# A change to a kernel

A Trainium2 kernel in Tile. Each change is traced through the code before it is run; then its result is given, and at the end why.

## The inputs

From the reference program:

~~~python
D_MODEL = 1024
BATCH = 1
SEQ = 512
DEPTH = 2
N_EVEN = (DEPTH + 1) // 2
N_ODD = DEPTH // 2
HEAD_DIM = 64
D_CONV_A = D_MODEL // 2
N_FOX_HEADS = (D_MODEL // 2) // HEAD_DIM
D_FOX = N_FOX_HEADS * HEAD_DIM
SHORT_CONV_WIDTH = 3
CONFORMER_CONV_WIDTH = 31
BLOCK_Q = 128
_FF_RAW = -(-8 * D_MODEL // 3)
D_FF = -(-_FF_RAW // 256) * 256
RMS_EPS = 1e-6
LN_EPS = 1e-5
OFF_GB = 0
OFF_GC = OFF_GB + D_CONV_A
OFF_XA = OFF_GC + D_CONV_A
OFF_Q = OFF_XA + D_CONV_A
OFF_K = OFF_Q + D_FOX
OFF_V = OFF_K + D_FOX
OFF_F = OFF_V + D_FOX
D_IN_EVEN = OFF_F + N_FOX_HEADS
kernel_name = "hybrid_shortconv_fox_conformer_swiglu"
_drawn_inputs = setup_inputs
def setup_inputs(seed: int = 0) -> dict:
    key = jax.random.key(seed)
    ks = jax.random.split(key, 20)
    f32 = jnp.float32
    nrm = lambda k, shape, s: (jax.random.normal(k, shape, f32) * s)
    gain = lambda k, shape: 1.0 + 0.05 * jax.random.normal(k, shape, f32)
    return {
        "x": jax.random.normal(ks[0], (BATCH, SEQ, D_MODEL), f32),
        "norm_mix_pre": gain(ks[1], (DEPTH, D_MODEL)),
        "norm_mix_post": gain(ks[2], (DEPTH, D_MODEL)),
        "norm_ffn_pre": gain(ks[3], (DEPTH, D_MODEL)),
        "norm_ffn_post": gain(ks[4], (DEPTH, D_MODEL)),
        "w_in": nrm(ks[5], (N_EVEN, D_MODEL, D_IN_EVEN), D_MODEL ** -0.5),
        "b_forget": 1.0 + 3.0 * jax.random.uniform(ks[6], (N_EVEN, N_FOX_HEADS), f32),
        "w_short_conv": nrm(ks[7], (N_EVEN, SHORT_CONV_WIDTH, D_CONV_A), SHORT_CONV_WIDTH ** -0.5),
        "w_out": nrm(ks[8], (N_EVEN, D_CONV_A + D_FOX, D_MODEL), (D_CONV_A + D_FOX) ** -0.5),
        "w_pw1": nrm(ks[9], (N_ODD, D_MODEL, 2 * D_MODEL), D_MODEL ** -0.5),
        "b_pw1": nrm(ks[10], (N_ODD, 2 * D_MODEL), 0.02),
        "w_dw": nrm(ks[11], (N_ODD, CONFORMER_CONV_WIDTH, D_MODEL), CONFORMER_CONV_WIDTH ** -0.5),
        "b_dw": nrm(ks[12], (N_ODD, D_MODEL), 0.02),
        "ln_g": gain(ks[13], (N_ODD, D_MODEL)),
        "ln_b": nrm(ks[14], (N_ODD, D_MODEL), 0.02),
        "w_pw2": nrm(ks[15], (N_ODD, D_MODEL, D_MODEL), D_MODEL ** -0.5),
        "b_pw2": nrm(ks[16], (N_ODD, D_MODEL), 0.02),
        "w_ffn_in": nrm(ks[17], (DEPTH, D_MODEL, 2 * D_FF), D_MODEL ** -0.5),
        "w_ffn_out": nrm(ks[18], (DEPTH, D_FF, D_MODEL), D_FF ** -0.5),
    }
def setup_inputs(seed=0):
    import zlib
    import numpy as np
    out = dict(_drawn_inputs(seed))
    spreads = {}
    factors = {'b_pw1': 4.777, 'ln_b': 5.17, 'b_pw2': 3.138}
    for name, (base, spread) in spreads.items():
        noise = np.random.default_rng([zlib.crc32(name.encode()), seed]).standard_normal(out[name].shape)
        drawn = base * np.exp(spread * noise) if base else spread * noise
        out[name] = __import__('jax').numpy.asarray(drawn.astype(out[name].dtype))
    for name, factor in factors.items():
        out[name] = (out[name] * factor).astype(out[name].dtype)
    return out
~~~

## The kernel

This version passes the check below.

~~~python
import numpy as np
import concourse.bass as bass
import concourse.tile as tile
from concourse import mybir
from concourse.masks import make_identity
F32 = mybir.dt.float32
FR = mybir.dt.float32r
I32 = mybir.dt.int32
AF = mybir.ActivationFunctionType
ALU = mybir.AluOpType
AX = mybir.AxisListType
P = 128
T = 512
D = 1024
NK = D // P
NF = 22
HALF = NF // 2
TB = T // P
HT = T // 2
NH = 8
HD = 64
TAPS = 31
PE_TAPS = (14, 14, 14, 14, 14, 14, 16, 24)
STAT0 = 16
STAT1 = 20
LAG = 2
LEAD = 6
FILL = 3.1
FILL_LAST = 2
MIXF0 = 1
MIXF1 = 2
MIXF2 = 1
POST0 = 5
POST1 = 15
AP0 = 3
AP1 = 7
BP0 = 2
BP1 = 6
LATE0 = 5
LATE1 = 10
MEAN0 = 14
MEAN1 = 20
NORM0 = 6
NORM1 = 16
WIDE = 5
KEPT = 6
WARM = 16
PAD = TAPS - 1
RMS_EPS = 1e-6
LN_EPS = 1e-5
NEG = -3.0e38
BANKS = {"g": 4, "s": 2, "p": 1, "o": 1}
V_MIX_PRE = 0
V_MIX_POST = V_MIX_PRE + 16
V_FFN_PRE = V_MIX_POST + 16
V_FFN_POST = V_FFN_PRE + 16
V_SC = V_FFN_POST + 16
V_PW1 = V_SC + 12
V_DW = V_PW1 + 16
V_BDW = V_DW + 8 * TAPS
V_LNG = V_BDW + 8
V_LNB = V_LNG + 8
V_PW2 = V_LNB + 8
V_BF = V_PW2 + 8
NV = V_BF + 1
def trunk(tc, x, vec, w_in, w_v, w_f, w_out, w_fi, w_fo, w_p1, w_p2, out):
    nc = tc.nc
    act = nc.scalar.activation
    tt = nc.vector.tensor_tensor
    ts = nc.vector.tensor_scalar
    stt = nc.vector.scalar_tensor_tensor
    mm = nc.tensor.matmul
    with tc.tile_pool(name="sb", bufs=1) as sb, tc.tile_pool(
        name="ps", bufs=1, space=bass.MemoryType.PSUM
    ) as pp, tc.tile_pool(name="dr", bufs=1, space=bass.MemoryType.DRAM) as dr:
        uid = [0]
        def alloc(tag, shape=(P, T), dt=F32, bufs=1):
            uid[0] += 1
            return sb.tile(list(shape), dt, name=f"{tag}_{uid[0]}", tag=tag, bufs=bufs)
        def psum(tag="g", shape=(P, T)):
            uid[0] += 1
            return pp.tile(list(shape), F32, name=f"p{tag}_{uid[0]}", tag=f"p{tag}", bufs=BANKS[tag])
        def slot(i, shape=(P, T), dt=FR):
            return alloc(f"z{i}", shape, dt)
        chunks = []
        def add(name, ap, spare=None):
            chunks.append((name, ap, spare))
        for m in range(4):
            add("in", w_in[:, m])
        for c in range(4):
            add("v", w_v[:, 2 * c : 2 * c + 2])
        for m in range(4, 20):
            add("in", w_in[:, m])
        for m in range(NK):
            add("out", w_out[:, m])
        def add_ffn(l):
            for hf in range(2):
                for i in range(HALF):
                    for s in range(2):
                        add("fi", w_fi[:, l, hf * HALF + i, s], s if (hf, i) == (0, 0) else None)
                for c in range(HALF):
                    add("fo", w_fo[:, l, hf, c])
        add_ffn(0)
        for i in range(NK):
            for s in range(2):
                add("p1", w_p1[:, i, s], s if i == 0 else None)
        for m in range(NK):
            add("p2", w_p2[:, m])
        add_ffn(1)
        split = []
        cursor = [0]
        spares = [None]
        def ensure(n, pieces=1):
            while len(split) < min(n, len(chunks)):
                name, ap, spare = chunks[len(split)]
                raw = alloc("wr", (P, D), F32, 2)
                if spare is None:
                    h = alloc("wh", (P, D), FR, 5)
                    l = alloc("wl", (P, D), FR, 5)
                else:
                    if spare == 0:
                        spares[0] = alloc("pth", (P, 2560), FR), alloc("ptl", (P, 2560), FR)
                    h, l = (t[:, spare * D : (spare + 1) * D] for t in spares[0])
                a = ap.shape[1]
                r3 = raw.rearrange("p (a b) -> p a b", a=a)
                for i in range(pieces):
                    cs = slice(i * D // pieces, (i + 1) * D // pieces)
                    ps = slice(i * a // pieces, (i + 1) * a // pieces)
                    nc.sync.dma_start(r3[:, ps], ap[:, ps])
                    act(h[:, cs], raw[:, cs], AF.Copy)
                    tt(out=l[:, cs], in0=raw[:, cs], in1=h[:, cs], op=ALU.subtract)
                split.append((name, h, l))
        def take(name, ahead=2):
            i = cursor[0]
            cursor[0] += 1
            ensure(i + 1 + ahead)
            assert split[i][0] == name, (split[i][0], name)
            return split[i][1], split[i][2]
        def blk(w, i):
            return w[0][:, i * P : (i + 1) * P], w[1][:, i * P : (i + 1) * P]
        def mm3(ps, wt, xt, first, last):
            wh, wl = wt
            xh, xl = xt
            mm(ps, wh, xh, start=first, stop=False)
            mm(ps, wh, xl, start=False, stop=False)
            mm(ps, wl, xh, start=False, stop=last)
        ident = alloc("ident", (P, P), F32)
        make_identity(nc, ident)
        ones = alloc("ones", (P, P), F32)
        nc.vector.memset(ones, 1.0)
        vecs = alloc("vecs", (P, NV), F32)
        def col(i, n=1):
            return vecs[:, i : i + n]
        class Sums:
            def __init__(self):
                self.acc = alloc("acc", bufs=2)
                self.n = [0, 0]
                self.last = [None, None]
            def room(self, hf, pool=False):
                if self.n[hf] == 0:
                    return self.acc[:, hf * HT : (hf + 1) * HT]
                return alloc("sqp" if pool else "sq", (P, HT), F32, 2)
            def put(self, hf, t, last, eng=None):
                acc = self.acc[:, hf * HT : (hf + 1) * HT]
                if last:
                    self.last[hf] = t
                elif self.n[hf]:
                    (eng or nc.gpsimd).tensor_tensor(out=acc, in0=acc, in1=t, op=ALU.add)
                self.n[hf] += 1
            def square(self, hf, src, last, eng=None, **extra):
                t = self.room(hf)
                act(t, src, AF.Square, **extra)
                self.put(hf, t, last, eng)
            def square_pool(self, hf, src, last):
                t = self.room(hf, True)
                nc.gpsimd.tensor_tensor(out=t, in0=src, in1=src, op=ALU.mult)
                self.put(hf, t, last)
            def cols(self, hf):
                ps = psum("p", (P, 2))
                acc = self.acc[:, hf * HT : (hf + 1) * HT]
                for i, a in enumerate((acc, self.last[hf])):
                    for j in range(2):
                        mm(ps[:, j : j + 1], a[:, j * P : (j + 1) * P], ones[:, 0:1],
                           start=i == j == 0, stop=i == j == 1)
                return ps
        def weave(units, inserts=()):
            todo = sorted(inserts, key=lambda x: x[0])
            n = 0
            while todo and todo[0][0] <= 0:
                todo.pop(0)[1]()
            for _ in units:
                n += 1
                while todo and todo[0][0] <= n:
                    todo.pop(0)[1]()
            for _, f in todo:
                f()
        def rsqrt_cols(sums, n, scale, eps):
            a = alloc("st_a", (P, 4), F32, 3)[:, :n]
            y = alloc("st_y", (P, 4), F32, 3)[:, :n]
            u = alloc("st_u", (P, 4), F32, 3)[:, :n]
            ts(out=a, in0=sums, scalar1=scale, scalar2=eps, op0=ALU.mult, op1=ALU.add)
            ts(out=y.bitcast(I32), in0=a.bitcast(I32), scalar1=-0.5, scalar2=float(0x5F3759DF),
               op0=ALU.mult, op1=ALU.add)
            ts(out=a, in0=a, scalar1=-0.5, scalar2=None, op0=ALU.mult)
            for _ in range(3):
                tt(out=u, in0=y, in1=y, op=ALU.mult)
                tt(out=u, in0=u, in1=a, op=ALU.mult)
                stt(out=y, in0=u, scalar=1.5, in1=y, op0=ALU.add, op1=ALU.mult)
            return y
        def spread(*cols):
            ps = psum("s")
            for j, c in enumerate(cols):
                dg = alloc("dg", (P, P), F32, 2)
                ts(out=dg, in0=ident, scalar1=c, scalar2=None, op0=ALU.mult)
                mm(ps[:, j * P : (j + 1) * P], ones, dg, start=True, stop=True)
            return ps
        def each(t, n):
            return [t[:, j : j + 1] for j in range(n)]
        def make_x(h, gcol, xh, xl, cs):
            act(xh[:, cs], h[:, cs], AF.Copy, scale=gcol)
            stt(out=xl[:, cs], in0=h[:, cs], scalar=gcol, in1=xh[:, cs], op0=ALU.mult, op1=ALU.subtract)
        h = [alloc(f"h{k}") for k in range(NK)]
        nc.sync.dma_start(h[0], x[:, 0])
        nc.scalar.dma_start(vecs, vec)
        ensure(1, 4)
        for k in range(1, NK):
            nc.sync.dma_start(h[k], x[:, k])
        wf_raw = slot(24, (P, NK * NH), F32)
        nc.scalar.dma_start(wf_raw, w_f)
        wf = slot(25, (P, NK * NH)), slot(22, (P, NK * NH))
        def x_tiles():
            return ([alloc(f"xh{k}", dt=FR) for k in range(NK)],
                    [alloc(f"xl{k}", dt=FR) for k in range(NK)])
        warm = psum("o")
        for _ in range(WARM):
            mm(warm[:, :P], ones, ones, start=True, stop=True)
        xh, xl = x_tiles()
        sums = Sums()
        for k in range(NK):
            g = col(V_MIX_PRE + k)
            ts(out=xh[k], in0=h[k], scalar1=g, scalar2=None, op0=ALU.mult)
            stt(out=xl[k], in0=h[k], scalar=g, in1=xh[k], op0=ALU.mult, op1=ALU.subtract)
            for hf in range(2):
                sums.square(hf, h[k][:, hf * HT : (hf + 1) * HT], k == NK - 1)
        act(wf[0], wf_raw, AF.Copy)
        tt(out=wf[1], in0=wf_raw, in1=wf[0], op=ALU.subtract)
        eye = alloc("eye", (P, P), FR)
        act(eye, ident, AF.Copy)
        R = alloc("R")
        rcol = alloc("rcol", (P, 4), F32)
        def stats0():
            for hf in range(2):
                nc.vector.tensor_copy(rcol[:, 2 * hf : 2 * hf + 2], rsqrt_cols(sums.cols(hf), 2, 1.0 / D, RMS_EPS))
        def stats1():
            act(R, spread(*each(rcol, 4)), AF.Copy)
        def gemm(name, done):
            w = take(name)
            ps = psum("g")
            for k in range(NK):
                mm3(ps, blk(w, k), (xh[k], xl[k]), k == 0, k == NK - 1)
                if k == NK - 1:
                    done(ps)
                yield
        xa, cv, ya, y = [None] * 4, [None] * 4, [None] * 4, [None] * 4
        def ev_xa(i, ps):
            xa[i] = slot(2 * i, dt=F32)
            tt(out=xa[i], in0=ps, in1=R, op=ALU.mult)
        def ev_gc(i, ps):
            u = slot(24 + i % 2, (P, T + PAD), F32)
            t = alloc("t", bufs=3)
            nc.gpsimd.memset(u[:, :2], 0.0)
            tt(out=t, in0=ps, in1=R, op=ALU.mult)
            tt(out=u[:, 2 : T + 2], in0=t, in1=xa[i], op=ALU.mult)
            c = alloc(f"m{i}")
            ts(out=c, in0=u[:, 0:T], scalar1=col(V_SC + 3 * i), scalar2=None, op0=ALU.mult)
            stt(out=c, in0=u[:, 1 : T + 1], scalar=col(V_SC + 3 * i + 1), in1=c, op0=ALU.mult, op1=ALU.add)
            stt(out=c, in0=u[:, 2 : T + 2], scalar=col(V_SC + 3 * i + 2), in1=c, op0=ALU.mult, op1=ALU.add)
            cv[i] = c
        def ev_gb(i, ps):
            t = alloc("t", bufs=3)
            tt(out=t, in0=ps, in1=R, op=ALU.mult)
            tt(out=t, in0=t, in1=cv[i], op=ALU.mult)
            yh, yl = slot(2 * i), slot(2 * i + 1)
            act(yh, t, AF.Copy)
            tt(out=yl, in0=t, in1=yh, op=ALU.subtract)
            ya[i] = (yh, yl)
        def chain(*gens):
            for g in gens:
                yield from g
        gate = {}
        def forget():
            pf = psum("p")
            for k in range(NK):
                ws = slice(k * NH, (k + 1) * NH)
                mm3(pf[:NH], (wf[0][:, ws], wf[1][:, ws]), (xh[k], xl[k]), k == 0, k == NK - 1)
            z = slot(16, (NH, T), F32)
            e = slot(17, (NH, T), F32)
            tt(out=z, in0=pf[:NH], in1=R[:NH], op=ALU.mult)
            ts(out=z, in0=z, scalar1=vecs[:NH, V_BF : V_BF + 1], scalar2=None, op0=ALU.add)
            stt(out=e, in0=z, scalar=-1.0, in1=z, op0=ALU.mult, op1=ALU.max)
            act(e, e, AF.Exp, scale=-1.0)
            act(e, e, AF.Ln, bias=1.0)
            stt(out=z, in0=z, scalar=0.0, in1=e, op0=ALU.min, op1=ALU.subtract)
            cf = slot(18, (NH, T), F32)
            nc.vector.tensor_tensor_scan(out=cf, data0=z, data1=z, initial=0.0, op0=ALU.add, op1=ALU.bypass)
            ncf = slot(19, (NH, T), F32)
            ts(out=ncf, in0=cf, scalar1=-1.0, scalar2=None, op0=ALU.mult)
            gate["dram"] = dr.tile([NH, T], F32, name="cdram")
            nc.sync.dma_start(gate["dram"], ncf)
            gate["c"] = cf
        def gate_cols():
            pt = psum("p")
            for b in range(TB):
                nc.tensor.transpose(pt[:, b * NH : (b + 1) * NH], gate["c"][:, b * P : (b + 1) * P], ident[:NH, :NH])
            gate["cols"] = alloc("ccol", (P, TB * NH), F32)
            nc.vector.tensor_copy(gate["cols"], pt[:, : TB * NH])
        v = []
        def values():
            pv = [psum("g") for _ in range(TB)]
            for c in range(4):
                w = take("v")
                for j in range(2):
                    k = 2 * c + j
                    wh, wl = w[0][:, j * T : (j + 1) * T], w[1][:, j * T : (j + 1) * T]
                    for b in range(TB):
                        bs = slice(b * P, (b + 1) * P)
                        mm(pv[b], xh[k][:, bs], wh, start=k == 0, stop=False)
                        mm(pv[b], xh[k][:, bs], wl, start=False, stop=False)
                        mm(pv[b], xl[k][:, bs], wh, start=False, stop=k == NK - 1)
                        yield
            for b in range(TB):
                vh, vl = slot(8 + 2 * b), slot(9 + 2 * b)
                act(vh, pv[b], AF.Copy, scale=rcol[:, b : b + 1])
                stt(out=vl, in0=pv[b], scalar=rcol[:, b : b + 1], in1=vh, op0=ALU.mult, op1=ALU.subtract)
                v.append((vh, vl))
        qk = {}
        def ev_qk(i, j, ps):
            t = alloc("t", bufs=3)
            stt(out=t, in0=ps, scalar=0.125 if j == 0 else 1.0, in1=R, op0=ALU.mult, op1=ALU.mult)
            if i % 2:
                th, tl = slot(16 + 2 * j), slot(17 + 2 * j)
            else:
                th, tl = alloc(f"m{4 + 2 * j}", dt=FR), alloc(f"m{5 + 2 * j}", dt=FR)
            act(th, t, AF.Copy)
            tt(out=tl, in0=t, in1=th, op=ALU.subtract)
            qk[i, j] = (th, tl)
        def blocks(t, e, b):
            if e == 0:
                return t.rearrange("p (r j) -> p r j", j=512)[:, 0 : b + 1, b * P : (b + 1) * P]
            return t.rearrange("p (r j) -> p r j", j=640)[:, 3 - b : 4, (b + 1) * P : (b + 2) * P]
        STEPS = [(b, e) for b in reversed(range(TB)) for e in range(2)]
        bias, prob, pts = {}, {}, {}
        def biases(i):
            for e in range(2):
                hd = 2 * i + e
                nb = alloc(f"h{e}")
                nc.scalar.dma_start(nb, gate["dram"][hd : hd + 1, :].partition_broadcast(P))
                nm = alloc(f"h{2 + e}")
                nc.gpsimd.affine_select(
                    out=nm.rearrange("p (b j) -> p b j", b=TB), in_=nb.rearrange("p (b j) -> p b j", b=TB),
                    compare_op=ALU.is_ge, fill=NEG, base=0, pattern=[[0, TB], [-1, P]], channel_multiplier=1)
                bias[i, e] = nb, nm
        def scores(i, j):
            b, e = STEPS[j]
            if j == 0:
                biases(i)
                pts[i] = alloc("pth", (P, 2560), FR), alloc("ptl", (P, 2560), FR)
            q, k = qk[i, 0], qk[i, 1]
            nb, nm = bias[i, e]
            hd = 2 * i + e
            rows = slice(e * HD, (e + 1) * HD)
            n = (b + 1) * P
            bs = slice(b * P, n)
            ps = psum("s")
            qh, ql = q[0][rows, bs], q[1][rows, bs]
            mm(ps[:, :n], qh, k[0][rows, :n], start=True, stop=False)
            mm(ps[:, :n], qh, k[1][rows, :n], start=False, stop=False)
            mm(ps[:, :n], ql, k[0][rows, :n], start=False, stop=True)
            s = alloc(f"h{4 + j % 4}")
            cc = gate["cols"][:, b * NH + hd : b * NH + hd + 1]
            if b:
                stt(out=s[:, : b * P], in0=nb[:, : b * P], scalar=cc, in1=ps[:, : b * P], op0=ALU.add, op1=ALU.add)
            stt(out=s[:, bs], in0=nm[:, bs], scalar=cc, in1=ps[:, bs], op0=ALU.add, op1=ALU.add)
            mx = alloc("mx", (P, 1), F32, 4)
            sm = alloc("sm", (P, 1), F32, 4)
            nc.vector.tensor_reduce(out=mx, in_=s[:, :n], axis=AX.X, op=ALU.max, negate=True)
            act(s[:, :n], s[:, :n], AF.Exp, bias=mx, accum_out=sm)
            nc.vector.reciprocal(out=sm, in_=sm)
            act(s[:, :n], s[:, :n], AF.Copy, scale=sm)
            prob[i, j] = s
        def turn(i, j):
            b, e = STEPS[j]
            n = (b + 1) * P
            s = prob.pop((i, j))
            pt = psum("p")
            for c in range(b + 1):
                o = c if e == 0 else b - c
                nc.tensor.transpose(pt[:, o * P : (o + 1) * P], s[:, c * P : (c + 1) * P], ident)
            p3 = pt[:, :n].rearrange("p (r j) -> p r j", j=P)
            th, tl = pts[i]
            act(blocks(th, e, b), p3, AF.Copy)
            tt(out=blocks(tl, e, b), in0=p3, in1=blocks(th, e, b), op=ALU.subtract)
        def mix(i, e):
            if e == 0:
                ys = 16 if i == 3 else 20 + 2 * i
                y[i] = slot(ys), slot(ys + 1)
            yh, yl = y[i]
            vs = slice(i * P, (i + 1) * P)
            th, tl = pts[i]
            rows = slice(e * HD, (e + 1) * HD)
            po = psum("o")
            for c in range(TB):
                o = 640 * c if e == 0 else 640 * (3 - c) + P * (c + 1)
                n = T - c * P
                mm3(po[:, c * P :], (v[c][0][:, vs], v[c][1][:, vs]),
                    (th[:, o : o + n], tl[:, o : o + n]), c == 0, c == TB - 1)
            act(yh[rows], po[rows], AF.Copy)
            tt(out=yl[rows], in0=po[rows], in1=yh[rows], op=ALU.subtract)
        def many(ev, idx):
            return chain(*(gemm("in", lambda ps, i=i: ev(i, ps)) for i in idx))
        early = []
        def stats1_():
            stats1()
            for i, ps in enumerate(early):
                ev_xa(i, ps)
        done0 = STAT1 // 8
        weave(chain(many(lambda i, ps: early.append(ps), range(done0)), many(ev_xa, range(done0, 4))),
              [(STAT0, stats0), (STAT1, stats1_)])
        forget()
        weave(values(), [(16, gate_cols)])
        def gemm_qk(i, j):
            return gemm("in", lambda ps: ev_qk(i, j, ps))
        wo, po = [], []
        def out_first():
            for m in range(4):
                wo.append(take("out"))
                po.append(psum("g"))
                for k in range(4):
                    mm3(po[m], blk(wo[m], k), ya[k], k == 0, False)
                    yield
        weave(chain(gemm_qk(0, 0), gemm_qk(0, 1)))
        work = []
        for i, ev in enumerate((ev_gc, ev_gc, ev_gb)):
            for j in range(2):
                work += [gemm_qk(i + 1, j), many(ev, [2 * i % 4 + j])]
        fill = chain(*work, many(ev_gb, [2, 3]), out_first())
        owed = [0.0]
        def filling(n):
            owed[0] += n
            while owed[0] >= 1:
                owed[0] -= 1
                next(fill, None)
        filling(LEAD)
        steps = 4 * len(STEPS)
        for g in range(steps + LAG + 1):
            if g < steps:
                scores(*divmod(g, 8))
            d = g - LAG - 1
            if d >= 0 and d % 8 == 7:
                filling(MIXF0)
                mix(d // 8, 0)
                filling(MIXF1)
                mix(d // 8, 1)
                filling(MIXF2)
            d = g - LAG
            if 0 <= d < steps:
                turn(*divmod(d, 8))
            filling(FILL if g < steps - 1 else FILL_LAST)
        weave(fill)
        y = ya + y
        class Boundary:
            def __init__(self, gpost, gpre, bias=None, kept=()):
                self.gpost, self.gpre, self.bias = gpost, gpre, bias
                self.s = list(kept) + [alloc(f"m{m}") for m in range(len(kept), NK)]
                self.sums = Sums()
                self.cols = {}
                if gpre is not None:
                    self.x = x_tiles()
                    self.R = alloc("R")
            def evict(self, m, ps, c0, cn, part=None):
                cs = slice(c0, c0 + cn)
                extra = {} if self.bias is None else {"bias": col(self.bias + m)}
                src = ps
                with tc.high_priority():
                    if part is not None:
                        tt(out=self.s[m][:, cs], in0=ps, in1=part[:, cs], op=ALU.add)
                        src = self.s[m][:, cs]
                        extra = {}
                    for c in range(c0, c0 + cn, HT):
                        self.sums.square(c // HT, src[:, c - c0 : c - c0 + HT], m == NK - 1, **extra)
                    if part is None:
                        act(self.s[m][:, cs], ps, AF.Identity if extra else AF.Copy, **extra)
            def post0(self, hf):
                self.cols[hf] = rsqrt_cols(self.sums.cols(hf), 2, 1.0 / D, RMS_EPS)
            def post1(self, hf):
                cs = slice(hf * HT, (hf + 1) * HT)
                if hf == 0 and self.gpre is not None:
                    self.pre = Sums()
                rp = spread(*each(self.cols[hf], 2))[:, :HT]
                for k in range(NK):
                    t = alloc("tb", (P, HT), F32, 2)
                    stt(out=t, in0=self.s[k][:, cs], scalar=col(self.gpost + k), in1=rp, op0=ALU.mult, op1=ALU.mult)
                    tt(out=hin[k][:, cs], in0=hin[k][:, cs], in1=t, op=ALU.add)
                    if self.gpre is None:
                        (nc.sync if k % 2 else nc.scalar).dma_start(out[:, k, cs], hin[k][:, cs])
                    else:
                        g = col(self.gpre + k)
                        act(self.x[0][k][:, cs], hin[k][:, cs], AF.Copy, scale=g)
                        stt(out=self.x[1][k][:, cs], in0=hin[k][:, cs], scalar=g, in1=self.x[0][k][:, cs],
                            op0=ALU.mult, op1=ALU.subtract)
                        self.pre.square_pool(hf, hin[k][:, cs], k == NK - 1)
            def pre0(self, hf):
                self.cols[hf] = rsqrt_cols(self.pre.cols(hf), 2, 1.0 / D, RMS_EPS)
            def pre1(self, hf):
                act(self.R[:, hf * HT : (hf + 1) * HT], spread(*each(self.cols[hf], 2))[:, :HT], AF.Copy)
            def steps(self, name, hf):
                return lambda: getattr(self, name)(hf)
        class Stream:
            def __init__(self, name, have=()):
                self.name, self.have = name, list(have)
            def __getitem__(self, i):
                while len(self.have) <= i // 8:
                    self.have.append(take(self.name))
                return blk(self.have[i // 8], i % 8)
        def rows(st, nk, rhs, ms, evict, base=0):
            for m in ms:
                ps = psum("g")
                for k in range(nk):
                    mm3(ps, st[(m - base) * nk + k], rhs[k], k == 0, k == nk - 1)
                    if k == nk - 1:
                        evict(m, ps, 0, T)
                    yield
        def half_rows(st, nk, rhs, ms, hf, evict, base=0, back={}):
            cs = slice(hf * HT, (hf + 1) * HT)
            for m in ms:
                ps = psum("g")[:, :HT]
                for k in range(nk):
                    mm3(ps, st[(m - base) * nk + k], (rhs[k][0][:, cs], rhs[k][1][:, cs]),
                        k == 0, k == nk - 1 and m not in back)
                    if k == nk - 1:
                        if m in back:
                            for j in range(2):
                                mm(ps, eye, back[m][j][:, cs], start=False, stop=j == 1)
                        evict(m, ps, hf * HT, HT)
                    yield
        def quads(w4, xt, hf, evict):
            cs = slice(hf * HT, (hf + 1) * HT)
            pb = [psum("g", (P, 2, HT)) for _ in range(2)]
            for lo in range(2):
                for k in range(NK):
                    for m in range(4):
                        wh, wl = blk(w4[m], k)
                        ps = pb[m // 2][:, m % 2]
                        if lo == 0:
                            mm(ps, wh, xt[0][k][:, cs], start=k == 0 and m % 2 == 0, stop=False)
                            mm(ps, wl, xt[0][k][:, cs], start=False, stop=False)
                        else:
                            mm(ps, wh, xt[1][k][:, cs], start=False, stop=k == NK - 1 and m % 2 == 1)
                    if lo and k == NK - 1:
                        evict(pb, hf * HT, HT)
                    yield
        def pairs(name, bd, lo, hi, evict):
            xh, xl = bd.x
            for p in range(lo, hi):
                ps = []
                for j in range(2):
                    w = take(name)
                    ps.append(psum("g"))
                    for k in range(NK):
                        mm3(ps[j], blk(w, k), (xh[k], xl[k]), k == 0, k == NK - 1)
                        if j == 1 and k == NK - 1:
                            evict(p, ps[0], ps[1], bd.R, 0, T)
                        yield
        def cross(bd, tail, name, evict):
            weave(tail(0))
            weave(tail(1), [(POST0, bd.steps("post0", 0)), (POST1, bd.steps("post1", 0))])
            w4 = [take(name, 0) for _ in range(4)]
            held = {}
            def ready(hf):
                bd.pre1(hf)
                for p in range(2):
                    evict(p, held[hf][p][:, 0], held[hf][p][:, 1], bd.R, hf * HT, HT)
            weave(quads(w4, bd.x, 0, lambda pb, c0, cn: held.update({0: pb})),
                  [(AP0, bd.steps("post0", 1)), (AP1, bd.steps("post1", 1))])
            weave(quads(w4, bd.x, 1, lambda pb, c0, cn: held.update({1: pb})),
                  [(BP0, bd.steps("pre0", 0)), (BP1, lambda: ready(0))])
            return [(LATE0, bd.steps("pre0", 1)), (LATE1, lambda: ready(1))]
        def glu_evict(g):
            def evict(p, pg, pu, R, c0, cn):
                cs = slice(c0, c0 + cn)
                if p % HALF not in g or g[p % HALF][0] != p:
                    g[p % HALF] = (p, slot(2 * (p % HALF)), slot(2 * (p % HALF) + 1))
                _, gh, gl = g[p % HALF]
                tg = alloc("t", bufs=3)[:, :cn]
                tu = alloc("t", bufs=3)[:, :cn]
                tt(out=tg, in0=pg, in1=R[:, cs], op=ALU.mult)
                act(tg, tg, AF.Silu)
                tt(out=tu, in0=pu, in1=R[:, cs], op=ALU.mult)
                tt(out=tu, in0=tu, in1=tg, op=ALU.mult)
                act(gh[:, cs], tu, AF.Copy)
                tt(out=gl[:, cs], in0=tu, in1=gh[:, cs], op=ALU.subtract)
            return evict
        def ffn(pre, g, late, gpost, gpre):
            evict = glu_evict(g)
            weave(pairs("fi", pre, 2, HALF, evict), late)
            part = {m: alloc(f"m{m}") for m in range(KEPT)}
            back = {m: (slot(22 + 2 * i), slot(23 + 2 * i)) for i, m in enumerate(range(KEPT, NK))}
            def keep(m, ps, c0, cn):
                if m < KEPT:
                    act(part[m], ps, AF.Copy)
                else:
                    act(back[m][0], ps, AF.Copy)
                    tt(out=back[m][1], in0=ps, in1=back[m][0], op=ALU.subtract)
            weave(rows(Stream("fo"), HALF, [g[i][1:] for i in range(HALF)], range(NK), keep))
            weave(pairs("fi", pre, HALF, NF, evict))
            bd = Boundary(gpost, gpre, kept=part.values())
            def done(m, ps, c0, cn):
                bd.evict(m, ps, c0, cn, part.get(m))
            st, rhs = Stream("fo"), [g[i][1:] for i in range(HALF)]
            weave(rows(st, HALF, rhs, range(WIDE), done))
            return bd, lambda hf: half_rows(st, HALF, rhs, range(WIDE, NK), hf, done, 0, back)
        hin = [alloc(f"h{k}") for k in range(NK)]
        for k in range(NK):
            nc.gpsimd.dma_start(hin[k], x[:, k])
        bd = Boundary(V_MIX_POST, V_FFN_PRE)
        for k in range(4, NK):
            for m in range(4):
                mm3(po[m], blk(wo[m], k), y[k], False, k == NK - 1)
                if k == NK - 1:
                    bd.evict(m, po[m], 0, T)
        st = Stream("out", wo)
        g = {}
        late = cross(bd, lambda hf: half_rows(st, NK, y, range(4, NK), hf, bd.evict), "fi", glu_evict(g))
        bd, tail = ffn(bd, g, late, V_FFN_POST, V_MIX_PRE + 8)
        vt = [None] * NK
        uu = {}
        wsh, wsl = slot(16, (P, NK * TAPS)), slot(17, (P, NK * TAPS))
        act(wsh, col(V_DW, NK * TAPS), AF.Copy)
        tt(out=wsl, in0=col(V_DW, NK * TAPS), in1=wsh, op=ALU.subtract)
        wsh, wsl = wsh.bitcast(F32), wsl.bitcast(F32)
        split_u = {}
        def halves_of(u, i):
            uh = slot((19, 22, 23)[i % 3], (P, T + PAD))
            ul = slot(24 + i % 2, (P, T + PAD))
            act(uh, u, AF.Copy)
            tt(out=ul, in0=u, in1=uh, op=ALU.subtract)
            return uh, ul
        diags = {}
        def diag(i, n):
            res = []
            nbig = 20 if i % 2 else 0
            if i % 2:
                big = alloc("pth", (P, 2560), FR), alloc("ptl", (P, 2560), FR)
            for j in range(n):
                if j < nbig:
                    dh, dl = (b[:, j * P : (j + 1) * P] for b in big)
                else:
                    q = j - nbig
                    if q % 4 == 0:
                        quad = slot(8 + q // 2 % 8), slot(9 + q // 2 % 8)
                    dh, dl = (b[:, (q % 4) * P : (q % 4 + 1) * P] for b in quad)
                jj = i * TAPS + j
                act(dh, ident, AF.Copy, scale=wsh[:, jj : jj + 1])
                act(dl, ident, AF.Copy, scale=wsl[:, jj : jj + 1])
                res.append((dh, dl))
            diags[i] = res
        def taps(i, cs, pc):
            uh, ul = split_u[i]
            n = len(diags[i])
            for j in range(n):
                js = slice(j + cs.start, j + cs.stop)
                mm3(pc, diags[i][j], (uh[:, js], ul[:, js]), j == 0, j == n - 1)
                yield
        def vector_taps(i, cs, a):
            u, n0 = uu[i], PE_TAPS[i]
            for n, j in enumerate(range(n0, TAPS)):
                w = col(V_DW + i * TAPS + j)
                src = u[:, j + cs.start : j + cs.stop]
                if n < 2:
                    extra = {"scalar2": col(V_BDW + i), "op1": ALU.add} if n == 0 else {"scalar2": None}
                    ts(out=a[n][:, cs], in0=src, scalar1=w, op0=ALU.mult, **extra)
                else:
                    stt(out=a[n % 2][:, cs], in0=src, scalar=w, in1=a[n % 2][:, cs], op0=ALU.mult, op1=ALU.add)
            tt(out=a[0][:, cs], in0=a[0][:, cs], in1=a[1][:, cs], op=ALU.add)
        def glu(p, pa, pg, R, c0, cn):
            cs = slice(c0, c0 + cn)
            if p not in uu:
                uu[p] = slot((18, 20, 21)[p % 3], (P, T + PAD), F32)
                nc.gpsimd.memset(uu[p][:, :PAD], 0.0)
            ta = alloc("t", bufs=3)[:, :cn]
            tg = alloc("t", bufs=3)[:, :cn]
            tt(out=tg, in0=pg, in1=R[:, cs], op=ALU.mult)
            act(tg, tg, AF.Sigmoid, bias=col(V_PW1 + 8 + p))
            tt(out=ta, in0=pa, in1=R[:, cs], op=ALU.mult)
            stt(out=uu[p][:, PAD + c0 : PAD + c0 + cn], in0=ta, scalar=col(V_PW1 + p), in1=tg,
                op0=ALU.add, op1=ALU.mult)
            if c0 + cn == T:
                split_u[p] = halves_of(uu[p], p)
                diag(p, PE_TAPS[p])
        FULL = slice(0, T)
        def conv(i):
            pc = psum("op"[i % 2])
            a = [alloc(f"m{2 * (i % 2) + n}") for n in range(2)]
            vector_taps(i, FULL, a)
            yield from taps(i, FULL, pc)
            c = alloc(f"z{i}")
            tt(out=c, in0=pc, in1=a[0], op=ALU.add)
            vt[i] = c
            if i == 0:
                nc.gpsimd.tensor_copy(lsum.acc, c)
                lsum.n = [1, 1]
            else:
                for hf in range(2):
                    lsum.put(hf, c[:, hf * HT : (hf + 1) * HT], i == NK - 2)
        late = cross(bd, tail, "p1", glu)
        lsum = Sums()
        weave(pairs("p1", bd, 2, 3, glu), late)
        weave(conv(0))
        for p in range(3, NK):
            weave(pairs("p1", bd, p, p + 1, glu))
            weave(conv(p - 2))
        weave(conv(NK - 2))
        mc = alloc("st_m", (P, 4), F32, 2)
        lsq = Sums()
        mean = []
        def mean0():
            for hf in range(2):
                ts(out=mc[:, 2 * hf : 2 * hf + 2], in0=lsum.cols(hf), scalar1=1.0 / (D - P), scalar2=None,
                   op0=ALU.mult)
        def mean1():
            mean.append(spread(*each(mc, TB)))
            for k in range(NK - 1):
                tt(out=vt[k], in0=vt[k], in1=mean[0], op=ALU.subtract)
                for hf in range(2):
                    lsq.square(hf, vt[k][:, hf * HT : (hf + 1) * HT], False, nc.gpsimd if hf else nc.vector)
        last = NK - 1
        vt[last] = alloc(f"z{last}")
        a7 = [alloc(f"m{2 * (last % 2) + n}") for n in range(2)]
        norm = {}
        def shift(hf):
            cs = slice(hf * HT, (hf + 1) * HT)
            tt(out=vt[last][:, cs], in0=norm[hf], in1=a7[0][:, cs], op=ALU.add)
            tt(out=vt[last][:, cs], in0=vt[last][:, cs], in1=mean[0][:, cs], op=ALU.subtract)
            lsq.square(hf, vt[last][:, cs], True)
        def norm0(hf):
            cs = slice(hf * HT, (hf + 1) * HT)
            q2 = lsq.cols(hf)
            sums = psum("o", (P, 2))
            for j in range(2):
                mm(sums[:, j : j + 1], vt[last][:, (2 * hf + j) * P : (2 * hf + j + 1) * P], ones[:, 0:1],
                   start=True, stop=True)
            dm = alloc("st_d", (P, 2), F32, 2)
            d2 = alloc("st_e", (P, 2), F32, 2)
            ts(out=dm, in0=sums, scalar1=-1.0 / D, scalar2=None, op0=ALU.mult)
            tt(out=d2, in0=dm, in1=dm, op=ALU.mult)
            stt(out=d2, in0=q2, scalar=1.0 / D, in1=d2, op0=ALU.mult, op1=ALU.subtract)
            r = rsqrt_cols(d2, 2, 1.0, LN_EPS)
            tt(out=dm, in0=dm, in1=r, op=ALU.mult)
            norm[hf] = r, dm
        def norm1(hf):
            cs = slice(hf * HT, (hf + 1) * HT)
            r, dm = norm[hf]
            rs = spread(*each(r, 2), *each(dm, 2))
            for k in range(NK):
                t = alloc("t", bufs=3)[:, :HT]
                tt(out=t, in0=vt[k][:, cs], in1=rs[:, :HT], op=ALU.mult)
                tt(out=t, in0=t, in1=rs[:, HT:], op=ALU.add)
                act(t, t, AF.Silu, scale=col(V_LNG + k), bias=col(V_LNB + k))
                act(yt[0][k][:, cs], t, AF.Copy)
                tt(out=yt[1][k][:, cs], in0=t, in1=yt[0][k][:, cs], op=ALU.subtract)
        yt = x_tiles()
        for hf in range(2):
            cs = slice(hf * HT, (hf + 1) * HT)
            vector_taps(last, cs, a7)
            norm[hf] = psum("g")[:, :HT]
            ins = ((MEAN0, mean0), (MEAN1, mean1)) if hf == 0 else (
                (NORM0, lambda: norm0(0)), (NORM1, lambda: norm1(0)))
            weave(taps(last, cs, norm[hf]), ins)
            shift(hf)
        bd = Boundary(V_MIX_POST + 8, V_FFN_PRE + 8, V_PW2)
        w4 = [take("p2", 0) for _ in range(4)]
        def ev4(pb, c0, cn):
            for m in range(4):
                bd.evict(m, pb[m // 2][:, m % 2], c0, cn)
        weave(quads(w4, yt, 0, ev4), [(2, lambda: norm0(1)), (6, lambda: norm1(1))])
        weave(quads(w4, yt, 1, ev4))
        st = Stream("p2")
        yt = list(zip(*yt))
        g = {}
        late = cross(bd, lambda hf: half_rows(st, NK, yt, range(4, NK), hf, bd.evict, 4), "fi", glu_evict(g))
        bd, tail = ffn(bd, g, late, V_FFN_POST + 8, None)
        weave(tail(0))
        weave(tail(1), [(POST0, bd.steps("post0", 0)), (POST1, bd.steps("post1", 0))])
        bd.post0(1)
        bd.post1(1)
def _tiles(w, order=None):
    k, m = w.shape
    return w.reshape(k // P, P, m // P, P).transpose(1, 2, 0, 3)
def _cols(v):
    return v.reshape(-1, P).T
def kernel(**inputs):
    import concourse.bacc as _bacc
    from concourse.bass_utils import run_bass_kernel_spmd as _run
    a = {k: np.asarray(v) for k, v in inputs.items()}
    nc = _bacc.Bacc("TRN2", target_bir_lowering=False, num_devices=1)
    win = a["w_in"][0]
    gb, gc, xa = (_tiles(win[:, i * 512 : (i + 1) * 512]) for i in range(3))
    q, k = (_tiles(win[:, 1536 + i * 512 : 2048 + i * 512]) for i in range(2))
    order = [xa[:, i] for i in range(4)] + [q[:, 0], k[:, 0]]
    for i, (c0, c1) in enumerate(((gc, gc), (gc, gc), (gb, gb))):
        order += [q[:, i + 1], c0[:, 2 * i % 4], k[:, i + 1], c1[:, 2 * i % 4 + 1]]
    order += [gb[:, 2], gb[:, 3]]
    fi, fo = [], []
    for l in range(2):
        t = _tiles(a["w_ffn_in"][l])
        fi.append(t.reshape(P, 2, NF, NK, P).transpose(0, 2, 1, 3, 4))
        t = _tiles(a["w_ffn_out"][l])
        fo.append(t.reshape(P, NK, 2, HALF, P).transpose(0, 2, 1, 3, 4).reshape(P, 2, HALF, NK, P))
    p1 = _tiles(a["w_pw1"][0]).reshape(P, 2, NK, NK, P).transpose(0, 2, 1, 3, 4)
    sc = a["w_short_conv"][0].reshape(3, 4, P).transpose(2, 1, 0).reshape(P, 12)
    dw = a["w_dw"][0].reshape(TAPS, NK, P).transpose(2, 1, 0).reshape(P, NK * TAPS)
    bf = np.zeros((P, 1), a["b_forget"].dtype)
    bf[:NH, 0] = a["b_forget"][0]
    vec = np.concatenate(
        [_cols(a["norm_mix_pre"]), _cols(a["norm_mix_post"]), _cols(a["norm_ffn_pre"]), _cols(a["norm_ffn_post"]),
         sc, _cols(a["b_pw1"]), dw, _cols(a["b_dw"]), _cols(a["ln_g"]), _cols(a["ln_b"]), _cols(a["b_pw2"]), bf],
        axis=1)
    arrays = {
        "x": a["x"][0].T.reshape(NK, P, T).transpose(1, 0, 2),
        "vec": vec,
        "w_in": np.stack(order, axis=1),
        "w_v": win[:, 2560:3072].reshape(NK, P, 512).transpose(1, 0, 2),
        "w_f": win[:, 3072:].reshape(NK, P, NH).transpose(1, 0, 2).reshape(P, NK * NH),
        "w_out": _tiles(a["w_out"][0]),
        "w_fi": np.stack(fi, axis=1),
        "w_fo": np.stack(fo, axis=1),
        "w_p1": p1,
        "w_p2": _tiles(a["w_pw2"][0]),
    }
    arrays = {k: np.ascontiguousarray(v) for k, v in arrays.items()}
    args = [
        nc.dram_tensor(k, v.shape, mybir.dt.from_np(v.dtype), kind="ExternalInput").ap() for k, v in arrays.items()
    ]
    args.append(nc.dram_tensor("out", (P, NK, T), F32, kind="ExternalOutput").ap())
    with tile.TileContext(nc, schedule_with_timeline_sim=True) as tc:
        with tc.manual_schedule(engines={mybir.EngineType.PE}):
            trunk(tc, *args)
    r = _run(nc, [arrays], core_ids=[0])
    return np.ascontiguousarray(r.results[0]["out"].transpose(1, 0, 2).reshape(D, T).T)[None]
~~~

## The check

Each version is built for the chip and then run in the instruction-level simulator with its race detector on. The run must end, and the outputs must be finite and agree with the reference within bounds. A version can fail by a data race, a semaphore race, a deadlock, NaN or inf, wrong values, a read of memory that it has not written, or a refusal by the build. The simulator fills memory that was never written with NaN and refuses most reads of bytes that still belong to an earlier tile. Tile gives a tile its slot at its first write; tiles of one tag take their slots in the order in which the code first writes them, while other ready work may be reordered; a deadlock over slots is found when the kernel is built.

## Change 1, to the kernel above

~~~diff
--- before.py
+++ after.py
@@ -199,13 +199,14 @@
             y = alloc("st_y", (P, 4), F32, 3)[:, :n]
             u = alloc("st_u", (P, 4), F32, 3)[:, :n]
             ts(out=a, in0=sums, scalar1=scale, scalar2=eps, op0=ALU.mult, op1=ALU.add)
-            ts(out=y.bitcast(I32), in0=a.bitcast(I32), scalar1=-0.5, scalar2=float(0x5F3759DF),
+            e = nc.gpsimd
+            e.tensor_scalar(out=y.bitcast(I32), in0=a.bitcast(I32), scalar1=-0.5, scalar2=float(0x5F3759DF),
                op0=ALU.mult, op1=ALU.add)
-            ts(out=a, in0=a, scalar1=-0.5, scalar2=None, op0=ALU.mult)
+            e.tensor_scalar(out=a, in0=a, scalar1=-0.5, scalar2=None, op0=ALU.mult)
             for _ in range(3):
-                tt(out=u, in0=y, in1=y, op=ALU.mult)
-                tt(out=u, in0=u, in1=a, op=ALU.mult)
-                stt(out=y, in0=u, scalar=1.5, in1=y, op0=ALU.add, op1=ALU.mult)
+                e.tensor_tensor(out=u, in0=y, in1=y, op=ALU.mult)
+                e.tensor_tensor(out=u, in0=u, in1=a, op=ALU.mult)
+                e.scalar_tensor_tensor(out=y, in0=u, scalar=1.5, in1=y, op0=ALU.add, op1=ALU.mult)
             return y
         def spread(*cols):
             ps = psum("s")
~~~

### Trace

1. The diff has one hunk, inside `rsqrt_cols`.
- The seed line `y.bitcast(I32) = a.bitcast(I32) * -0.5 + 0x5F3759DF` moves from VectorE to GpSimd. It reads tag `st_a` and writes tag `st_y`, both int32 views of shape (128, n).
- The in-place `a = a * -0.5` moves to GpSimd and touches `st_a`.
- Inside the three-trip loop, the two `tensor_tensor` multiplies into `u` (tag `st_u`) move to GpSimd.
- The `scalar_tensor_tensor` that updates `y` moves to GpSimd.
- The first `ts(out=a, in0=sums, ...)` stays on VectorE. No pool, tag, `bufs` value or shape changes.

2. Does GpSimd receive a PSUM operand? The Trainium skill, "PSUM — Partial Sum Buffer", states that GpSimd can neither read nor write PSUM.
- The callers pass `sums.cols(hf)`, `self.sums.cols(hf)` and `self.pre.cols(hf)`, which are `psum("p", (P, 2))` tiles. `norm0` passes `d2`, an SBUF tile.
- `sums` is read only by the unchanged `ts(out=a, in0=sums, ...)` on VectorE.
- The moved lines name only `a`, `y` and `u`, which come from `alloc`, that is `sb.tile`. The PSUM question closes there.

3. Who writes each tile before its first read? All callers use n = 2, so each operand is 128 partitions by 8 bytes.
- `a` is written by the VectorE `ts`, then read by the seed line.
- `y` is written by the seed line before trip 0 reads it in `u = y*y`.
- `u` is written in trip 0 before `u = u*a` reads it.
- Trips 1 and 2 read only `a`, written before the loop, the `y` that the trip before wrote, and the `u` written in the same trip. Columns 2 and 3 of each tile are never read.

4. Is the chain ordered?
- The hand-off of `a` from VectorE to GpSimd is a read after a write on one tile, and Tile generates the semaphore for it.
- So is the hand-back of `y` to `tensor_copy(rcol...)`, to `ts(out=dg, in0=ident, scalar1=c...)` in `spread`, and to `tt(out=dm, in0=dm, in1=r...)`.
- The Trainium skill, "GPSIMD Engine Reference", warns that consecutive Pool instructions are no barrier between cores. The hazard it describes is reading partitions that another core wrote.
- Here each op maps partition p to partition p, so core k rereads only its own partitions 16k to 16k+15. The warning does not reach this chain.

5. Can slots or queue order deadlock?
- `st_a`, `st_y` and `st_u` keep 3 slots each. The calls in `stats0` take two slots, and `post0(0)` takes the third.
- `post0(1)` needs the first `y` released. That happens after the `rcol` copy, long before.
- In `cross` the order is post0(0), post1(0), post0(1), post1(1), pre0(0), ready(0), pre0(1), ready(1). Each `y` is consumed by its `spread` before the next call, so at most two are live.
- The GpSimd neighbours are `square_pool` and the `put` adds. They feed `pre.cols`, which feeds the chain, and the dependence runs one way in program order.
- The `hin` loads on the GpSimd queue wait for the attention tiles under tags `h0` to `h7`. Those need `R`, and hence the `stats0` chain, which the code issues earlier. No cycle forms.

6. Does the seed keep its value?
- It needs the int32 operand converted to fp32, multiplied by -0.5, added to 1597463007 and converted back.
- The Trainium skill, "GPSIMD Engine Reference", says the ordinary elementwise path computes in fp32, with the exact integer path given for an all-integer `TENSOR_TENSOR` add.
- With a = 1.0 the bits are 1065353216. The result is 1597463007 − 532676608 = 1064786399, about 0.966 as a float.
- A rounding difference of up to 128 units in that integer is a relative change near 1e-5. Three Newton trips take a 3.4 % error to about 2e-3, then 5e-6, then fp32 rounding.

7. Is each instruction legal on GpSimd?
- fp32 `tensor_tensor` on GpSimd is described in the reference quoted above.
- For `tensor_scalar` with int32 input and output and float immediates, the Trainium skill does not say.
- For `scalar_tensor_tensor`, the skill lists it only among the VectorE instructions, and no printed line issues it on `nc.gpsimd`. It fuses a scalar add with a two-tensor multiply. Whether GpSimd has it is decided by builder code that is left out.
- This step stays open. If the engine lacks either form, the first call from `stats0` meets it while the kernel is being built.

8. Weighing.
- Steps 2 to 6 close on printed lines: no PSUM operand, no unwritten read, no unordered access, no slot cycle and no loss of accuracy.
- The one open place is step 7. The riskiest new access is `e.scalar_tensor_tensor(out=y, in0=u, scalar=1.5, in1=y, ...)`. Its data side is closed by the SBUF `alloc` lines and by the seed write of `y`. Its legality on this engine is supported by no printed line.
- An instruction documented only for VectorE, together with the int32 `tensor_scalar`, makes a refusal at build slightly more likely than a pass. Such a refusal would come before any run on every schedule. If the build accepts both, the version is expected to pass.

Verdict before the run: the build refuses it (chance of passing: 42 in 100).

### Result

The version was refused by the build.

~~~text
ValueError: I-288: Engine Pool is invalid for TensorScalarPtr instruction. Must be DVE. A scalar_tensor_tensor runs only on the Vector engine (DVE), and the compiler refuses the program. Use nc.vector.scalar_tensor_tensor
  line 428, in trunk: weave(chain(many(lambda i, ps: early.append(ps), range(done0)), many(ev_xa, range(done0, 4))),
  line 194, in weave: todo.pop(0)[1]()
  line 254, in stats0: nc.vector.tensor_copy(rcol[:, 2 * hf : 2 * hf + 2], rsqrt_cols(sums.cols(hf), 2, 1.0 / D, RMS_EPS))
  line 209, in rsqrt_cols: e.scalar_tensor_tensor(out=y, in0=u, scalar=1.5, in1=y, op0=ALU.add, op1=ALU.mult)
~~~

## Trying a fix

Step 7 left this open: I-288 rejects `e.scalar_tensor_tensor` (TensorScalarPtr on Pool, line 209), reached from `stats0`. The repair must add 1.5 and multiply by `y` with forms that Pool was already allowed to issue above it: `tensor_scalar` into `u`, then `tensor_tensor`.

~~~diff
--- before.py
+++ after.py
@@ -207,5 +207,6 @@
                 e.tensor_tensor(out=u, in0=y, in1=y, op=ALU.mult)
                 e.tensor_tensor(out=u, in0=u, in1=a, op=ALU.mult)
-                e.scalar_tensor_tensor(out=y, in0=u, scalar=1.5, in1=y, op0=ALU.add, op1=ALU.mult)
+                e.tensor_scalar(out=u, in0=u, scalar1=1.5, scalar2=None, op0=ALU.add)
+                e.tensor_tensor(out=y, in0=u, in1=y, op=ALU.mult)
             return y
         def spread(*cols):
~~~

The two lines use only instruction forms that line 209 was reached past, on SBUF tiles already written, with each partition staying on its own core. The sum lands in `u`, which the next trip overwrites, so no slot is added. The remaining risks are the int32 seed on Pool, whose conversion may differ, and a later build stage refusing it; three Newton trips absorb a small rounding difference. A pass is likely. Chance of passing: 85 in 100.

The patched version passed the check.

The pass confirms that the build accepts the two replacement lines and that the outputs, with the int32 seed on GpSimd, stay within bounds; the patched version was not run on a chip. The patch cures the fault: the refused instruction is gone, and the update of `y` stays on GpSimd at the price of one more instruction in each trip. The code shows no other `scalar_tensor_tensor` on GpSimd to mend. The repair did not have to use GpSimd forms, as the try's "must" says: the message itself names `nc.vector.scalar_tensor_tensor`, which would take this one update back to VectorE.

## Why change 1 failed

An instruction must exist on the engine that issues it; operands that this engine can reach are not enough. The rule comes from the build's message, which allows a `scalar_tensor_tensor` on the Vector engine alone. Before the change the update of `y` went through `stt = nc.vector.scalar_tensor_tensor`, which bound it to that engine.

On a chip. The build refuses this version, so no program exists and nothing reaches a chip.

The trace in hindsight. Step 7 decided it: it named the refused instruction as one of its two doubts and placed a refusal at the first call from `stats0`. It rested on left-out builder code, so step 8's "slightly more likely" was a guess, which the message settles.

Step 7's other doubt, the int32 `tensor_scalar` on GpSimd, is settled by the patched version, which keeps that line and passes. The same run agrees with steps 3 to 6: no unwritten read, race or slot deadlock was reported, and the values held. It does not measure the seed's rounding alone, so step 6's bound on it remains an inference. Step 5's list of GpSimd neighbours is incomplete: `memset`, `affine_select` and `tensor_copy` lines run there too, and the `put` adds also feed `sums.cols` and `lsq.cols`, not `pre.cols` alone. The patched version was nevertheless built without a deadlock.

To carry over. When instructions are moved to another engine, check each one by name for legality on that engine, not only its operands' memory.
